# A change to a kernel

A Trainium2 kernel in Tile for eight cores. Each change is traced through the code before it is run; then its result is given, and at the end why.

## The inputs

From the reference program:

~~~python
D_MODEL = 1024
BATCH = 1
SEQ = 256
DEPTH = 1
MEM_LEN = 256
W_A = D_MODEL
A_CONV = 3
W_B = D_MODEL
B_CONV = 31
X_HEADS = 4
X_HEAD_DIM = D_MODEL // X_HEADS
W_X = X_HEADS * X_HEAD_DIM
N_BRANCH = 3
N_IN = 3 * W_A + 2 * W_B + W_X + N_BRANCH * D_MODEL
SPLITS = [W_A, 2 * W_A, 3 * W_A, 3 * W_A + 2 * W_B, 3 * W_A + 2 * W_B + W_X]
N_GROUPS = 4
EXPERTS_PER_GROUP = 8
N_EXPERTS = N_GROUPS * EXPERTS_PER_GROUP
TOP_K_IN_GROUP = 2
D_FF_EXPERT = D_MODEL // 2
EPS = 1e-6
kernel_name = "hybrid_gated_conv_xattn_hmoe"
_drawn_inputs = setup_float32
def setup_float32(seed: int = 0) -> dict:
    key = jax.random.key(0)
    ks = jax.random.split(key, 26)
    f32 = jnp.float32
    nrm = lambda k, shape, scale: jax.random.normal(k, shape, f32) * scale
    L, D = DEPTH, D_MODEL
    return {
        "x": nrm(ks[0], (BATCH, SEQ, D), 1.0),
        "mem": nrm(ks[1], (BATCH, MEM_LEN, D), 1.0),
        "mix_norm_g": 1.0 + nrm(ks[2], (L, D), 0.02),
        "mem_norm_g": 1.0 + nrm(ks[3], (L, D), 0.02),
        "w_in": nrm(ks[4], (L, D, N_IN), D ** -0.5),
        "b_gate": nrm(ks[5], (L, N_BRANCH * D), 0.02),
        "conv_a_w": nrm(ks[6], (L, A_CONV, W_A), A_CONV ** -0.5),
        "w_out_a": nrm(ks[7], (L, W_A, D), W_A ** -0.5),
        "b_glu": nrm(ks[8], (L, 2 * W_B), 0.02),
        "conv_b_w": nrm(ks[9], (L, B_CONV, W_B), B_CONV ** -0.5),
        "conv_b_b": nrm(ks[10], (L, W_B), 0.02),
        "ln_b_g": 1.0 + nrm(ks[11], (L, W_B), 0.02),
        "ln_b_b": nrm(ks[12], (L, W_B), 0.02),
        "w_out_b": nrm(ks[13], (L, W_B, D), W_B ** -0.5),
        "b_out_b": nrm(ks[14], (L, D), 0.02),
        "w_kv": nrm(ks[15], (L, D, 2 * W_X), D ** -0.5),
        "w_out_x": nrm(ks[16], (L, W_X, D), W_X ** -0.5),
        "w_o": nrm(ks[17], (L, D, D), D ** -0.5),
        "ffn_norm_g": 1.0 + nrm(ks[18], (L, D), 0.02),
        "w_group": nrm(ks[19], (L, D, N_GROUPS), D ** -0.5),
        "b_group": nrm(ks[20], (L, N_GROUPS), 0.01),
        "w_router": nrm(ks[21], (L, D, N_EXPERTS), D ** -0.5),
        "b_router": nrm(ks[22], (L, N_EXPERTS), 0.01),
        "w_gate_up": nrm(ks[23], (L, N_EXPERTS, D, 2 * D_FF_EXPERT), D ** -0.5),
        "w_down": nrm(ks[24], (L, N_EXPERTS, D_FF_EXPERT, D), D_FF_EXPERT ** -0.5),
        "final_norm_g": 1.0 + nrm(ks[25], (D,), 0.02),
    }
def setup_float32(seed=0):
    import zlib
    import numpy as np
    out = dict(_drawn_inputs(seed))
    spreads = {}
    factors = {'mem_norm_g': 8.0,
     'b_gate': 5.542,
     'b_glu': 2.888,
     'conv_b_b': 2.955,
     'ln_b_g': 28.153,
     'ln_b_b': 24.594,
     'b_out_b': 19.254,
     'b_group': 50.04,
     'b_router': 36.1,
     'final_norm_g': 7.851,
     'ffn_norm_g': 6.869}
    for name, (base, spread) in spreads.items():
        noise = np.random.default_rng([zlib.crc32(name.encode()), seed]).standard_normal(out[name].shape)
        drawn = base * np.exp(spread * noise) if base else spread * noise
        out[name] = jnp.asarray(drawn.astype(out[name].dtype))
    for name, factor in factors.items():
        out[name] = (out[name] * factor).astype(out[name].dtype)
    return out
def setup_inputs():
    return {k: jnp.asarray(v).astype(jnp.bfloat16) for k, v in setup_float32(0).items()}
~~~

## The kernel

This version passes the check below. Lines that stand in the diff are not repeated here, as marked.

~~~python
import concourse.bass as bass
from concourse import mybir
from concourse.masks import make_identity, make_upper_triangular
BF = mybir.dt.bfloat16
F16 = mybir.dt.float16
F32 = mybir.dt.float32
ALU = mybir.AluOpType
ACTF = mybir.ActivationFunctionType
AX = mybir.AxisListType
EPS = 1e-6
CAP = 64
BIG = 1e30
NT = 20
def input_shard_spec():
    eight = ("core_a", "core_b", "hbm")
    return {
        "w_gate_up": (None, eight, None, None),
        "w_down": (None, eight, None, None),
        "conv_b_w": (None, None, eight),
        "conv_a_w": (None, None, eight),
        "conv_b_b": (None, eight),
        "ln_b_g": (None, eight),
        "ln_b_b": (None, eight),
        "b_out_b": (None, eight),
        "w_out_a": (None, None, eight),
        "w_out_b": (None, None, eight),
        "w_out_x": (None, None, eight),
        "w_o": (None, None, eight),
        "w_group": (None, eight, None),
        "w_router": (None, eight, None),
    }
def kernel(tc, ins, outs):
    nc = tc.nc
    with (
        tc.sbuf_pool(name="moe", bufs=1) as mp,
        tc.sbuf_pool(name="keep", bufs=1) as kp,
# ... lines 37 to 43 stand in the diff
    out = outs[0]
    G = [list(range(8))]
    V, S, P, T, D = nc.vector, nc.scalar, nc.gpsimd, nc.tensor, nc.sync
    cur = []
    nbank = [0]
    def sb(shape, dt, name, tag=None, bufs=None):
        kw = {"bufs": bufs} if bufs else {}
# ... lines 51 to 57 stand in the diff
    cur.append(first.__enter__())
    raw = sb([128, 4, 1024], BF, "raw")
# ... lines 60 to 75 stand in the diff
    make_identity(nc, idb[:])
    P.dma_start(out=vsB[16:24], in_=rows128("mem_norm_g"))
# ... lines 78 to 84 stand in the diff
    warm = keep([128, 1], F32, "warm")
    S.activation(warm[:], zw[:, 0:1], ACTF.Tanh)
    pid = D.partition_id()
    pidt = T.partition_id()
# ... lines 89 to 109 stand in the diff
    w_av = wload("w_av", wi, c128, 128)
# ... lines 111 to 254 stand in the diff
    S.activation(thg[:], thg[:], ACTF.Tanh, bias=hb[:, 0:1], scale=0.5)
    V.tensor_tensor(vb[:], ps_v[:, 0:256], rB[:], ALU.mult)
    V.tensor_scalar(vb[:], vb[:], col(8), None, ALU.add)
    V.scalar_tensor_tensor(up[:, 30:286], thg[:], 1.0, vb[:], ALU.add, ALU.mult)
    u2 = sb([128, 2, 286], F16, "u2")
    S.copy(u2[:, 0], up[:])
# ... lines 261 to 294 stand in the diff
    st = sb([128, 4], F32, "st")
# ... lines 296 to 323 stand in the diff
    kk = sb([128, 2, 2, 256], F16, "kk")
# ... lines 325 to 336 stand in the diff
    lv = sb([128, 2], F32, "lv")
    V.tensor_tensor(lv[:], sr[:, 0:2], sr[:, 0:2], ALU.mult)
    V.tensor_tensor(lv[:], sr[:, 2:4], lv[:], ALU.subtract)
    V.tensor_scalar(lv[:], lv[:], 0.0, EPS, ALU.max, ALU.add)
    rsq(lv[:])
# ... lines 342 to 375 stand in the diff
    pr = sb([128, 2, 256], F16, "pr")
# ... lines 377 to 406 stand in the diff
        for m in range(2):
# ... lines 408 to 437 stand in the diff
    ps_yx = bank()
    XAv = XA[:].rearrange("p (d th) h (b t) -> p d b h th t", th=2, b=2)
    for h in range(2):
        for d in range(4):
            for b in range(2):
                T.matmul(ps_yx[:, 0:256], w_ox[:, 2 * d + b], XAv[:, d, b, h], start=(h == 0 and d == 0 and b == 0), stop=(h == 1 and d == 3 and b == 1))
    ps_ya = proj(w_oa, [A])
    mx_ = sb([128, 256], F32, "mx_", "k32")
    V.tensor_tensor(mx_[:], ps_yx[:, 0:256], sg[2][:], ALU.mult)
    V.tensor_tensor(mb[:], mb[:], mx_[:], ALU.add)
    ma = sb([128, 256], F32, "ma", "q32")
    V.tensor_tensor(ma[:], ps_ya[:, 0:256], sg[0][:], ALU.mult)
    V.tensor_tensor(ma[:], ma[:], mb[:], ALU.add)
# ... lines 451 to 478 stand in the diff
    ps_l = bank()
# ... lines 480 to 513 stand in the diff
    V.tensor_tensor(
        em[:].rearrange("p a (g e) -> p a g e", g=4),
        lg[:, :, 4:36].rearrange("p a (g e) -> p a g e", g=4),
        pen[:].unsqueeze(3).to_broadcast([128, 2, 4, 8]), ALU.add)
    top = sb([128, 2, 8], F32, "top")
    for a in range(2):
        V.max(top[:, a], em[:, a])
    mask = sb([128, 2, 32], F16, "mask")
    V.tensor_tensor(mask[:], em[:], top[:, :, 1:2].to_broadcast([128, 2, 32]), ALU.is_ge)
    ps_p = bank()
    T.matmul(ps_p[:, 0:32], ut[:], mask[:, 0], start=True, stop=True)
    T.matmul(ps_p[:, 32:64], ut[:], mask[:, 1], start=True, stop=False)
# ... lines 526 to 549 stand in the diff
    wsum = sb([128, 2], F32, "wsum")
    V.tensor_reduce(wsum[:], we[:], AX.X, ALU.add)
    V.tensor_tensor(wsum[:], wsum[:], gs[:], ALU.mult)
    V.reciprocal(wsum[:], wsum[:])
# ... lines 554 to 637 stand in the diff
~~~

## The check

Each version is built for the chip and then run in the instruction-level simulator with its race detector on. The run must end, and the outputs must be finite and agree with the reference within bounds. A version can fail by a data race, a semaphore race, a deadlock, NaN or inf, wrong values, a read of memory that it has not written, or a refusal by the build. The simulator fills memory that was never written with NaN and refuses most reads of bytes that still belong to an earlier tile. Tile gives a tile its slot at its first write; tiles of one tag take their slots in the order in which the code first writes them, while other ready work may be reordered; a deadlock over slots is found when the kernel is built.

## Change 1, to the kernel above

~~~diff
--- before.py
+++ after.py
@@ -37,7 +37,7 @@
         tc.psum_pool(name="ps", bufs=1) as pp,
     ):
         E = mybir.EngineType
-        with tc.manual_schedule(engines={E.PE, E.Activation, E.DVE}):
+        with tc.manual_schedule(engines={E.PE, E.Activation, E.DVE, E.Pool, E.SP}):
             body(tc, ins, outs, mp, kp, pp)
 def body(tc, ins, outs, mp, kp, pp):
     nc = tc.nc
@@ -51,7 +51,7 @@
         return cur[-1].tile(shape, dt, name=name, tag=tag or name, **kw)
     def keep(shape, dt, name):
         return kp.tile(shape, dt, name=name)
-    def bank(tag="mm", bufs=5, dt=F32):
+    def bank(tag="mm", bufs=6, dt=F32):
         nbank[0] += 1
         return pp.tile([128, 512 if dt == F32 else 1024], dt, name=f"b{nbank[0]}", tag=tag, bufs=bufs)
     first = tc.sbuf_pool(name="first", bufs=1)
@@ -60,16 +60,17 @@
     xt, mt = raw[:, 0:2], raw[:, 2:4]
     xs = ins["x"][0].rearrange("(a p) d -> p a d", p=128)
     ms = ins["mem"][0].rearrange("(a p) d -> p a d", p=128)
+    def rows128(nm):
+        return ins[nm][0].rearrange("(j p) -> j p", p=128)
     vsA = sb([8, 128], BF, "vsA")
     vsB = sb([55, 128], BF, "vsB")
     vsC = sb([39, 128], BF, "vsC")
     S.dma_start(out=xt[:, 0], in_=xs[:, 0])
-    S.dma_start(out=xt[:, 1], in_=xs[:, 1])
-    def rows128(nm):
-        return ins[nm][0].rearrange("(j p) -> j p", p=128)
-    D.dma_start(out=vsA[:], in_=rows128("mix_norm_g"))
+    D.dma_start(out=xt[:, 1], in_=xs[:, 1])
+    S.dma_start(out=vsA[:], in_=rows128("mix_norm_g"))
     D.dma_start(out=vsB[24:55], in_=ins["conv_b_w"][0])
-    D.dma_start(out=vsB[0:16], in_=rows128("b_glu"))
+    S.dma_start(out=vsB[0:16], in_=rows128("b_glu"))
+    D.dma_start(out=vsC[12:36], in_=rows128("b_gate"))
     neg = keep([128, 2], F32, "neg")
     P.memset(neg[:], -0.5)
     idb = keep([128, 128], BF, "idb")
@@ -78,7 +79,6 @@
     P.dma_start(out=vsC[0:8], in_=rows128("ffn_norm_g"))
     for i, nm in enumerate(("conv_b_b", "ln_b_g", "ln_b_b", "b_out_b")):
         P.dma_start(out=vsC[8 + i:9 + i], in_=ins[nm][:, :])
-    P.dma_start(out=vsC[12:36], in_=rows128("b_gate"))
     P.dma_start(out=vsC[36:39], in_=ins["conv_a_w"][0])
     zw = keep([128, 512], BF, "zw")
     V.memset(zw[:], 0.0)
@@ -89,21 +89,24 @@
     pidv = V.partition_id()
     wi = ins["w_in"][0].rearrange("(k p) n -> p k n", p=128)
     wkv = ins["w_kv"][0].rearrange("(k p) n -> p k n", p=128)
+    paced = []
+    def ld(o, i):
+        paced.append(D.dma_start(out=o, in_=i))
     def wload(name, src, off, n):
         t = sb([128, 8, n], BF, name)
-        D.dma_start(out=t[:], in_=src[:, :, bass.ds(off, n)])
+        ld(t[:], src[:, :, bass.ds(off, n)])
         return t
     def wload0(name):
         t = sb([128, 8, 128], BF, name)
-        D.dma_start(out=t[:], in_=ins[name][0].rearrange("(k p) n -> p k n", p=128))
+        ld(t[:], ins[name][0].rearrange("(k p) n -> p k n", p=128))
         return t
     c128 = pid * 128
     head = pid // 2
     w_gl = sb([128, 2, 8, 128], BF, "w_gl")
-    D.dma_start(out=w_gl[:, 0], in_=wi[:, :, bass.ds(c128 + 4096, 128)])
-    D.dma_start(out=w_gl[:, 1], in_=wi[:, :, bass.ds(c128 + 3072, 128)])
+    ld(w_gl[:, 0], wi[:, :, bass.ds(c128 + 4096, 128)])
+    ld(w_gl[:, 1], wi[:, :, bass.ds(c128 + 3072, 128)])
     w_gg, w_gv = w_gl[:, 0], w_gl[:, 1]
-    D.dma_start(out=mt, in_=ms)
+    ld(mt, ms)
     w_q = wload("w_q", wi, head * 256 + 5120, 256)
     w_k = wload("w_k", wkv, head * 256, 256)
     w_v = wload("w_v", wkv, head * 256 + 1024, 256)
@@ -111,144 +114,122 @@
     w_gc = wload("w_gc", wi, c128 + 2048, 128)
     w_gb = wload("w_gb", wi, c128 + 1024, 128)
     w_g = [wload(f"w_g{b}", wi, c128 + 6144 + 1024 * b, 128) for b in range(3)]
-    w_oa = wload0("w_out_a")
     w_ob = wload0("w_out_b")
     w_ox = wload0("w_out_x")
+    w_oa = wload0("w_out_a")
     w_o = wload0("w_o")
     xo = sb([128, 2, 128], BF, "xo")
     D.dma_start(out=xo[:], in_=xs[:, :, bass.ds(c128, 128)])
     wr = sb([128, 36], BF, "wr")
     D.dma_start(out=wr[:, 0:4], in_=ins["w_group"][0])
     D.dma_start(out=wr[:, 4:36], in_=ins["w_router"][0])
-    rows = keep([1, 1064], BF, "rows")
+    rows = keep([1, 296], BF, "rows")
     D.dma_start(out=rows[:, 0:4], in_=ins["b_group"][:, :])
     D.dma_start(out=rows[:, 4:36], in_=ins["b_router"][:, :])
-    D.dma_start(out=rows[:, 40:1064], in_=ins["final_norm_g"][:].unsqueeze(0))
-    gu, dn, moe_dmas = [], [], []
+    D.dma_start(out=rows[:, 40:168], in_=ins["final_norm_g"][:].unsqueeze(0)[:, bass.ds(c128, 128)])
+    D.dma_start(out=rows[:, 168:296], in_=ins["ffn_norm_g"][:, bass.ds(c128, 128)])
+    gu, dn = [], []
     for e in range(4):
         gu.append(mp.tile([128, 8, 1024], BF, name=f"gu{e}"))
         dn.append(mp.tile([128, 4, 1024], BF, name=f"dn{e}"))
-    def mload(dst, src, n):
-        for q in range(n):
-            moe_dmas.append(D.dma_start(out=dst[:, 2 * q:2 * q + 2], in_=src[:, 2 * q:2 * q + 2]))
-    for pr_ in range(2):
-        for e in (2 * pr_, 2 * pr_ + 1):
-            mload(gu[e], ins["w_gate_up"][0, e].rearrange("(k p) n -> p k n", p=128), 4)
-        for e in (2 * pr_, 2 * pr_ + 1):
-            mload(dn[e], ins["w_down"][0, e].rearrange("(k p) n -> p k n", p=128), 2)
+    for q in range(2):
+        for e in (2 * q, 2 * q + 1):
+            src = ins["w_gate_up"][0, e].rearrange("(k p) n -> p k n", p=128)
+            for i in range(4):
+                ld(gu[e][:, 2 * i:2 * i + 2], src[:, 2 * i:2 * i + 2])
+        for e in (2 * q, 2 * q + 1):
+            src = ins["w_down"][0, e].rearrange("(k p) n -> p k n", p=128)
+            for i in range(2):
+                ld(dn[e][:, 2 * i:2 * i + 2], src[:, 2 * i:2 * i + 2])
     dep = mybir.DependencyInfo(mybir.DependencyClass.Sync, mybir.DependencyReason.DATA)
-    for i in range(3, len(moe_dmas)):
-        tc.add_manual_dep(moe_dmas[i].ins, moe_dmas[i - 3].ins.name, dep, reason="pace")
+    for i in range(3, len(paced)):
+        tc.add_manual_dep(paced[i].ins, paced[i - 3].ins.name, dep, reason="pace")
     id32 = keep([128, 128], F32, "id32")
     make_identity(nc, id32[:])
     idf = keep([128, 128], F16, "idf")
     make_identity(nc, idf[:])
-    ones = keep([128, 128], F16, "ones")
-    P.memset(ones[:], 1.0)
-    onesb = keep([1, 128], BF, "onesb")
-    P.memset(onesb[:], 1.0)
-    up = sb([128, 286], F32, "up")
-    P.memset(up[:, 0:30], 0.0)
-    ga = sb([128, 258], F32, "ga")
-    P.memset(ga[:, 0:2], 0.0)
-    pay32 = keep([128, 2, 64], F32, "pay")
-    P.memset(pay32[:], 0.0)
-    fin32 = keep([128, 2, 68], F32, "fin")
-    P.memset(fin32[:], 0.0)
-    ut = keep([128, 128], F16, "ut")
-    make_upper_triangular(nc, ut[:], val=1.0, diag=False)
-    iot = keep([128, CAP], F32, "iot")
-    P.iota(iot[:], pattern=[[1, CAP]], base=1, channel_multiplier=0, allow_small_or_imprecise_dtypes=True)
     def rsq(t):
         P.tensor_tensor(t, t, neg[:], ALU.pow)
-    def gather(src, dst, pat="R p f -> S p R f"):
-        with tc.collective(replica_groups=G, shared_outs=[dst], sems=1) as cc:
-            (r,) = cc.sems
-            inc = cc.remote_dma_broadcast_einops(dst, src, remote_sem=r, repeat=pat)
-            cc.wait_inc(r, inc, acquire=[dst])
-    def gather2(srcs, dsts):
-        with tc.collective(replica_groups=G, shared_outs=[d[:] for d in dsts], sems=2) as cc:
-            rs_ = cc.sems
-            incs = [cc.remote_dma_broadcast_einops(d[:], s_, remote_sem=r, repeat="R p f -> S p R f") for s_, d, r in zip(srcs, dsts, rs_)]
-            for d, r, inc in zip(dsts, rs_, incs):
-                cc.wait_inc(r, inc, acquire=[d[:]])
-    wps = bank()
-    for i in range(5):
-        T.matmul(wps[:], zw[:, 0:128], zw[:], start=True, stop=True)
+    def collective(dsts):
+        cm = tc.collective(replica_groups=G, shared_outs=[d[:] for d in dsts], sems=len(dsts))
+        return cm, cm.__enter__()
+    def bcast(cc, i, src, dst, pat="R p f -> S p R f", **kw):
+        cc.wait_later = getattr(cc, "wait_later", [])
+        kw = kw or {"repeat": pat}
+        inc = cc.remote_dma_broadcast_einops(dst[:], src, remote_sem=cc.sems[i], **kw)
+        cc.wait_inc(cc.sems[i], inc, acquire=[dst[:]])
+    sta = sb([128, 8, 4], F32, "sta")
+    cm1, cc1 = collective([sta])
+    def burn(n, src=None):
+        ps = bank("tp", 2, BF)[:].bitcast(F32)
+        for i in range(n):
+            T.matmul(ps[:], zw[:, 0:128], zw[:], start=True, stop=True)
+    burn(5)
     ss = sb([128, 2], F32, "ss")
     junk = sb([128, 1024], BF, "junk")
     junk2 = sb([128, 1024], BF, "junk2", "mT")
     vt = keep([128, 68], F32, "vt")
+    vtr = keep([128, 40], F32, "vtr")
     vpa = bank()
     vpab = vpa[:].bitcast(BF)
     hb = keep([128, 32], F32, "hb")
+    dgs = sb([128, NT, 128], BF, "dgs")
     def col(i):
         return vt[:, i:i + 1]
+    def tr(ps, src, a):
+        for j in range(8):
+            T.transpose(ps[j % 2][:, (j // 2) * 256 + a * 128:(j // 2) * 256 + a * 128 + 128], src[:, a, j * 128:(j + 1) * 128], idb[:])
+    def split(ps, both, j, gc):
+        sl = ps[j % 2][:, (j // 2) * 256:(j // 2) * 256 + 256]
+        S.activation(both[:, 0, j], sl, ACTF.Copy, scale=col(gc + j))
+        V.scalar_tensor_tensor(both[:, 1, j], sl, col(gc + j), both[:, 0, j], ALU.mult, ALU.subtract)
+    def dg(eng, k):
+        if eng is S:
+            S.activation(dgs[:, k], idb[:], ACTF.Copy, scale=hb[:, 1 + k:2 + k])
+        else:
+            eng.tensor_scalar(dgs[:, k], idb[:], hb[:, 1 + k:2 + k], None, ALU.mult)
+    V.scalar_tensor_tensor(junk2[:], xt[:, 0], 1.0, xt[:, 0], ALU.mult, ALU.mult, accum_out=ss[:, 0:1])
+    S.activation(junk[:], xt[:, 1], ACTF.Square, accum_out=ss[:, 1:2])
+    xps = [bank("tp", 2, BF) for _ in range(2)]
     T.transpose(vpab[:, 0:8], vsA[:], idb[0:8, 0:8])
+    tr(xps, xt, 0)
+    tr(xps, xt, 1)
     T.transpose(vpab[:, 64:119], vsB[:], idb[0:55, 0:55])
     V.tensor_copy(vt[:, 0:8], vpab[:, 0:8])
-    V.scalar_tensor_tensor(junk2[:], xt[:, 0], 1.0, xt[:, 0], ALU.mult, ALU.mult, accum_out=ss[:, 0:1])
-    vtr = keep([128, 40], F32, "vtr")
+    rs = sb([128, 2], F32, "rs")
+    V.tensor_scalar(rs[:], ss[:], 1.0 / 1024, EPS, ALU.mult, ALU.add)
+    rsq(rs[:])
+    V.tensor_copy(vt[:, 10:41], vpab[:, 88:119])
     V.tensor_copy(vtr[:, 0:16], vpab[:, 64:80])
-    V.tensor_copy(vt[:, 41:49], vpab[:, 80:88])
-    V.tensor_copy(vt[:, 10:41], vpab[:, 88:119])
     V.tensor_copy(vt[:, 8:10], vtr[:, 0:16].rearrange("p (s c) -> p s c", c=8)[:, :, bass.ds(pidv, 1)].rearrange("p s c -> p (s c)"))
     V.tensor_scalar(hb[:], vt[:, 9:41], 0.5, None, ALU.mult)
-    dgs = sb([128, NT, 128], BF, "dgs")
-    for k in range(8):
-        V.tensor_scalar(dgs[:, k], idb[:], hb[:, 1 + k:2 + k], None, ALU.mult)
-    for k in range(NT - 4, NT):
-        P.tensor_scalar(dgs[:, k], idb[:], hb[:, 1 + k:2 + k], None, ALU.mult)
-    xps = [bank("tp", 2, BF) for _ in range(2)]
-    for a in range(2):
-        for j in range(8):
-            T.transpose(xps[j % 2][:, (j // 2) * 256 + a * 128:(j // 2) * 256 + a * 128 + 128], xt[:, a, j * 128:(j + 1) * 128], idb[:])
-    S.activation(junk[:], xt[:, 1], ACTF.Square, accum_out=ss[:, 1:2])
-    def split(ps, both, j, gc, eng):
-        sl = ps[j % 2][:, (j // 2) * 256:(j // 2) * 256 + 256]
-        S.activation(both[:, 0, j], sl, ACTF.Copy, scale=col(gc + j))
-        if eng is P:
-            t = cur[-1].tile([128, 256], F32, name="s32", tag="s32", bufs=2)
-            S.activation(t[:], sl, ACTF.Copy, scale=col(gc + j))
-            P.tensor_tensor(both[:, 1, j], t[:], both[:, 0, j], ALU.subtract)
-        else:
-            V.scalar_tensor_tensor(both[:, 1, j], sl, col(gc + j), both[:, 0, j], ALU.mult, ALU.subtract)
-    rs = sb([128, 2], F32, "rs")
+    V.tensor_copy(vt[:, 41:49], vpab[:, 80:88])
+    NP = NT // 2
+    for k in range(NT - NP, NT):
+        dg(P, k)
     xT = sb([128, 2, 8, 256], BF, "xT")
     ps_g, ps_v = bank(), bank()
-    def acc(ps, w, rhs, i, j, c0=0):
-        T.matmul(ps, w[:, j, c0:c0 + 128], rhs, start=(i == 0 and j == 0), stop=(i == 1 and j == 7))
     rB = sb([128, 256], F32, "rB")
     rp = bank()
     def spread(src, dst):
         for a in range(2):
             T.matmul(dst[:, a * 128:(a + 1) * 128], src[:, a:a + 1].to_broadcast([128, 128]), id32[:], start=True, stop=True)
     for j in range(8):
-        split(xps, xT, j, 0, V)
-        if j == 1:
-            V.tensor_scalar(rs[:], ss[:], 1.0 / 1024, EPS, ALU.mult, ALU.add)
-            rsq(rs[:])
+        split(xps, xT, j, 0)
         for i in range(2):
             for ps, w in ((ps_g, w_gg), (ps_v, w_gv)):
                 T.matmul(ps[:, 0:256], w[:, j, :], xT[:, i, j], start=(i == 0 and j == 0), stop=(i == 1 and j == 7))
         if j == 5:
             spread(rs, rp)
     S.copy(rB[:], rp[:, 0:256])
-    vpb = bank()
-    vpbb = vpb[:].bitcast(BF)
-    T.transpose(vpbb[:, 0:39], vsC[:], idb[0:39, 0:39])
-    V.tensor_copy(vt[:, 49:61], vpbb[:, 0:12])
-    V.tensor_copy(vt[:, 64:67], vpbb[:, 36:39])
-    V.tensor_copy(vtr[:, 0:24], vpbb[:, 12:36])
-    V.tensor_copy(vt[:, 61:64], vtr[:, 0:24].rearrange("p (s c) -> p s c", c=8)[:, :, bass.ds(pidv, 1)].rearrange("p s c -> p (s c)"))
-    V.tensor_copy(vt[:, 67:68], vt[:, 49:57][:, bass.ds(pidv, 1)])
-    for k in range(8, NT - 4):
-        V.tensor_scalar(dgs[:, k], idb[:], hb[:, 1 + k:2 + k], None, ALU.mult)
+    for k in range(NT - NP):
+        dg(S if k % 2 else V, k)
     mps = [bank("tp", 2, BF) for _ in range(2)]
-    for j in range(8):
-        for a in range(2):
-            T.transpose(mps[j % 2][:, (j // 2) * 256 + a * 128:(j // 2) * 256 + a * 128 + 128], mt[:, a, j * 128:(j + 1) * 128], idb[:])
+    tr(mps, mt, 0)
+    tr(mps, mt, 1)
     mT = sb([128, 2, 8, 256], BF, "mT")
+    up = sb([128, 286], F32, "up")
+    P.memset(up[:, 0:30], 0.0)
     thg = sb([128, 256], F32, "thg")
     vb = sb([128, 256], F32, "vb")
     V.tensor_tensor(thg[:], ps_g[:, 0:256], rB[:], ALU.mult)
@@ -261,34 +242,48 @@
     V.tensor_tensor(u2[:, 1], up[:], u2[:, 0], ALU.subtract)
     th = (pidt % 2) * 128
     thv = (pidv % 2) * 128
-    qps = [bank(), bank()]
-    def qproj(b, js):
-        for j in js:
+    ps_q = bank()
+    def qproj(b):
+        for j in range(8):
             for i in range(2):
-                T.matmul(qps[b][:, 0:128], w_q[:, j, b * 128:b * 128 + 128], xT[:, i, j, bass.ds(th, 128)], start=(i == 0 and j == 0), stop=(i == 1 and j == 7))
-    qproj(0, range(8))
-    qproj(1, range(4))
+                T.matmul(ps_q[:, b * 128:b * 128 + 128], w_q[:, j, b * 128:b * 128 + 128], xT[:, i, j, bass.ds(th, 128)], start=(i == 0 and j == 0), stop=(i == 1 and j == 7))
+    qproj(0)
+    qproj(1)
+    for j in range(8):
+        split(mps, mT, j, 41)
     ps_c = bank()
     for i in range(2):
         for k in range(NT):
             T.matmul(ps_c[:, 0:256], dgs[:, k], u2[:, i, k:k + 256], start=(i == 0 and k == 0), stop=(i == 1 and k == NT - 1))
+    vpb = bank()
+    vpbb = vpb[:].bitcast(BF)
+    T.transpose(vpbb[:, 0:39], vsC[:], idb[0:39, 0:39])
     cv = [sb([128, 256], F32, f"cv{i}") for i in range(2)]
-    V.tensor_scalar(cv[0][:], up[:, NT:NT + 256], hb[:, 1 + NT:2 + NT], col(57), ALU.mult, ALU.add)
-    V.tensor_scalar(cv[1][:], up[:, NT + 1:NT + 257], hb[:, 2 + NT:3 + NT], None, ALU.mult)
+    for i in range(2):
+        V.tensor_scalar(cv[i][:], up[:, NT + i:NT + i + 256], hb[:, 1 + NT + i:2 + NT + i], None, ALU.mult)
     for k in range(NT + 2, 31):
         c_ = cv[(k - NT) % 2]
         V.scalar_tensor_tensor(c_[:], up[:, k:k + 256], hb[:, 1 + k:2 + k], c_[:], ALU.mult, ALU.add)
-    V.tensor_tensor(cv[0][:], cv[0][:], cv[1][:], ALU.add)
-    V.tensor_tensor(cv[0][:], cv[0][:], ps_c[:, 0:256], ALU.add)
-    for j in range(8):
-        split(mps, mT, j, 41, V if j % 2 else P)
+    V.tensor_copy(vt[:, 49:61], vpbb[:, 0:12])
+    V.tensor_tensor(cv[1][:], cv[0][:], cv[1][:], ALU.add)
+    V.scalar_tensor_tensor(cv[0][:], ps_c[:, 0:256], col(57), cv[1][:], ALU.add, ALU.add)
     ssm = sb([128, 2], F32, "ssm")
     for a in range(2):
         S.activation(junk[:], mt[:, a], ACTF.Square, accum_out=ssm[:, a:a + 1])
     P.tensor_scalar(ssm[:], ssm[:], 1.0 / 1024, EPS, ALU.mult, ALU.add)
     rsq(ssm[:])
-    qproj(1, range(4, 8))
-    ps_ct = bank("ct", 1)
+    def proj(w, rhs, c0=0, ps=None, js=range(8)):
+        ps = ps or bank()
+        n = 8 * len(rhs)
+        for j in js:
+            for i, r in enumerate(rhs):
+                k = j * len(rhs) + i
+                T.matmul(ps[:, 0:256], w[:, j, c0:c0 + 128], r[:, j], start=(k == 0), stop=(k == n - 1))
+        return ps
+    mTs = [mT[:, 0], mT[:, 1]]
+    xTs = [xT[:, 0], xT[:, 1]]
+    k0 = proj(w_k, mTs, 0, js=range(4))
+    ps_ct = bank()
     for a in range(2):
         T.matmul(ps_ct[:, a * 128:(a + 1) * 128], cv[0][:, a * 128:(a + 1) * 128], id32[:], start=True, stop=True)
     ct = ps_ct[:, 0:256].rearrange("p (a c) -> p a c", a=2)
@@ -296,28 +291,18 @@
     V.tensor_reduce(st[:, 0:2], ct, AX.X, ALU.add)
     for a in range(2):
         S.activation(junk[:, 0:128], ct[:, a], ACTF.Square, accum_out=st[:, 2 + a:3 + a])
-    sta = sb([128, 8, 4], F32, "sta")
-    gather(st[:], sta[:])
-    def proj(w, rhs, c0=0):
-        ps = bank()
-        n = 8 * len(rhs)
-        for i, r in enumerate(rhs):
-            for j in range(8):
-                k = i * 8 + j
-                T.matmul(ps[:, 0:256], w[:, j, c0:c0 + 128], r[:, j], start=(k == 0), stop=(k == n - 1))
-        return ps
-    mTs = [mT[:, 0], mT[:, 1]]
-    xTs = [xT[:, 0], xT[:, 1]]
-    kps = [proj(w_k, mTs, 0)]
+    bcast(cc1, 0, st[:], sta)
+    cm1.__exit__(None, None, None)
+    proj(w_k, mTs, 0, k0, range(4, 8))
     rpm = bank()
     spread(ssm, rpm)
-    kps.append(proj(w_k, mTs, 128))
+    kps = [k0, proj(w_k, mTs, 128)]
     rBm = sb([128, 256], F32, "rBm")
     S.copy(rBm[:], rpm[:, 0:256])
     q32 = sb([128, 2, 128], F32, "q32")
     qq = sb([128, 2, 2, 128], F16, "qq")
     for b in range(2):
-        V.tensor_tensor(q32[:, b], qps[b][:, 0:128], rB[:, bass.ds(thv, 128)], ALU.mult)
+        V.tensor_tensor(q32[:, b], ps_q[:, b * 128:b * 128 + 128], rB[:, bass.ds(thv, 128)], ALU.mult)
     S.copy(qq[:, 0], q32[:])
     V.tensor_tensor(qq[:, 1], q32[:], qq[:, 0], ALU.subtract)
     k32 = sb([128, 2, 256], F32, "k32")
@@ -325,12 +310,20 @@
     for b in range(2):
         V.tensor_tensor(k32[:, b], kps[b][:, 0:256], rBm[:], ALU.mult)
         S.copy(kk[:, 0, b], k32[:, b])
+    for b in range(2):
         V.tensor_tensor(kk[:, 1, b], k32[:, b], kk[:, 0, b], ALU.subtract)
+    SG = [sb([128, 8, 256], F16, "SGh", "w_gl"), sb([128, 8, 256], F16, "SGl", "w_q")]
+    XA = sb([128, 8, 2, 256], F16, "XA", "raw")
+    XAf = XA[:].rearrange("p r h f -> p r (h f)")
+    A = sb([128, 8, 256], F16, "A")
+    cm2, cc2 = collective([SG[0], SG[1], XAf, A])
+    V.tensor_copy(vt[:, 64:67], vpbb[:, 36:39])
+    V.tensor_copy(vtr[:, 0:24], vpbb[:, 12:36])
+    V.tensor_copy(vt[:, 61:64], vtr[:, 0:24].rearrange("p (s c) -> p s c", c=8)[:, :, bass.ds(pidv, 1)].rearrange("p s c -> p (s c)"))
+    V.tensor_copy(vt[:, 67:68], vt[:, 49:57][:, bass.ds(pidv, 1)])
     half = keep([128, 5], F32, "half")
-    P.tensor_scalar(half[:, 0:2], vt[:, 58:60], 0.5, None, ALU.mult)
-    P.tensor_scalar(half[:, 2:5], vt[:, 61:64], 0.5, None, ALU.mult)
-    gw = keep([128, 36], F32, "gw")
-    P.tensor_scalar(gw[:], wr[:], col(67), None, ALU.mult)
+    V.tensor_scalar(half[:, 0:2], vt[:, 58:60], 0.5, None, ALU.mult)
+    V.tensor_scalar(half[:, 2:5], vt[:, 61:64], 0.5, None, ALU.mult)
     sr = sb([128, 4], F32, "sr")
     V.tensor_reduce(sr[:], sta[:].rearrange("p r f -> p f r"), AX.X, ALU.add)
     V.tensor_scalar(sr[:], sr[:], 1.0 / 1024, None, ALU.mult)
@@ -342,34 +335,24 @@
     nu = sb([128, 2, 128], F32, "nu")
     for a in range(2):
         V.tensor_scalar(nu[:, a], ct[:, a], sr[:, a:a + 1], lv[:, a:a + 1], ALU.subtract, ALU.mult)
-    vps = []
-    for a in range(2):
+    ps_s = bank()
+    HL = ((0, 0), (0, 1), (1, 0))
+    n = 0
+    for h1, h2 in HL:
+        for b in range(2):
+            T.matmul(ps_s[:, 0:256], qq[:, h1, b], kk[:, h2, b], start=(n == 0), stop=(n == 5))
+            n += 1
+    def vproj(a):
         ps = bank()
         for i in range(2):
             for j in range(8):
                 T.matmul(ps[:, 0:256], mT[:, i, j, a * 128:(a + 1) * 128], w_v[:, j, :], start=(i == 0 and j == 0), stop=(i == 1 and j == 7))
-        vps.append(ps)
-        if a == 0:
-            ps_s = bank()
-            HL = ((0, 0), (0, 1), (1, 0))
-            n = 0
-            for b in range(2):
-                for h1, h2 in HL:
-                    T.matmul(ps_s[:, 0:256], qq[:, h1, b], kk[:, h2, b], start=(n == 0), stop=(n == 5))
-                    n += 1
+        return ps
+    vps = [vproj(0)]
     ps_n = bank()
     for a in range(2):
         T.matmul(ps_n[:, a * 128:(a + 1) * 128], nu[:, a], id32[:], start=True, stop=True)
-    lth = sb([128, 256], F32, "lth", "thg")
-    S.activation(lth[:], ps_n[:, 0:256], ACTF.Tanh, bias=half[:, 1:2], scale=half[:, 0:1])
-    ls = sb([128, 256], F32, "ls", "vb")
-    V.tensor_scalar(ls[:], ps_n[:, 0:256], half[:, 0:1], half[:, 1:2], ALU.mult, ALU.add)
-    V.scalar_tensor_tensor(ls[:], lth[:], 1.0, ls[:], ALU.add, ALU.mult)
-    sp = sb([128, 2, 256], F16, "sp")
-    S.copy(sp[:, 0], ls[:])
-    V.tensor_tensor(sp[:, 1], ls[:], sp[:, 0], ALU.subtract)
-    SG = [sb([128, 8, 256], F16, "SGh", "w_gl"), sb([128, 8, 256], F16, "SGl", "w_q")]
-    gather2([sp[:, 0], sp[:, 1]], SG)
+    vps.append(vproj(1))
     mx = sb([128, 1], F32, "mx")
     sm = sb([128, 1], F32, "sm")
     pe = sb([128, 256], F32, "pe")
@@ -377,30 +360,35 @@
     V.tensor_reduce(mx[:], ps_s[:, 0:256], AX.X, ALU.max)
     V.tensor_scalar(mx[:], mx[:], -0.0625, None, ALU.mult)
     S.activation(pe[:], ps_s[:, 0:256], ACTF.Exp, bias=mx[:], scale=0.0625, accum_out=sm[:])
+    lth = sb([128, 256], F32, "lth", "thg")
+    S.activation(lth[:], ps_n[:, 0:256], ACTF.Tanh, bias=half[:, 1:2], scale=half[:, 0:1])
+    ls = sb([128, 256], F32, "ls", "vb")
     V.reciprocal(sm[:], sm[:])
     V.tensor_scalar(pe[:], pe[:], sm[:], None, ALU.mult)
     S.copy(pr[:, 0], pe[:])
     V.tensor_tensor(pr[:, 1], pe[:], pr[:, 0], ALU.subtract)
+    V.tensor_scalar(ls[:], ps_n[:, 0:256], half[:, 0:1], half[:, 1:2], ALU.mult, ALU.add)
+    V.scalar_tensor_tensor(ls[:], lth[:], 1.0, ls[:], ALU.add, ALU.mult)
+    sp = sb([128, 2, 256], F16, "sp")
+    S.copy(sp[:, 0], ls[:])
+    V.tensor_tensor(sp[:, 1], ls[:], sp[:, 0], ALU.subtract)
+    bcast(cc2, 0, sp[:, 0], SG[0])
+    bcast(cc2, 1, sp[:, 1], SG[1])
     vv = sb([128, 2, 2, 256], F16, "vv")
     for a in range(2):
         S.activation(vv[:, a, 0], vps[a][:, 0:256], ACTF.Copy, scale=ssm[:, a:a + 1])
         V.scalar_tensor_tensor(vv[:, a, 1], vps[a][:, 0:256], ssm[:, a:a + 1], vv[:, a, 0], ALU.mult, ALU.subtract)
     ps_av = proj(w_av, xTs)
-    ps_gc = proj(w_gc, xTs)
     pst = bank("tp", 2, F16)
     for h in range(2):
         for m in range(2):
             c = (2 * h + m) * 128
             T.transpose(pst[:, c:c + 128], pr[:, h, m * 128:(m + 1) * 128], idf[:])
     pT = sb([128, 2, 2, 128], F16, "pT")
-    pTf = pT[:].rearrange("p h m t -> p (h m t)")
-    S.copy(pTf[:], pst[:, 0:512])
-    rB2 = sb([128, 256], F32, "rB2", "s32", 2)
-    P.tensor_tensor(rB2[:], rB[:], rB[:], ALU.mult)
-    av = sb([128, 256], F32, "av", "k32")
-    V.tensor_tensor(av[:], ps_av[:, 0:256], rB2[:], ALU.mult)
-    V.tensor_tensor(ga[:, 2:258], ps_gc[:, 0:256], av[:], ALU.mult)
-    ps_gb = proj(w_gb, xTs)
+    S.copy(pT[:].rearrange("p h m t -> p (h m t)"), pst[:, 0:512])
+    rB2 = sb([128, 256], F32, "rB2")
+    V.tensor_tensor(rB2[:], rB[:], rB[:], ALU.mult)
+    ps_gc = proj(w_gc, xTs)
     ps_x = bank()
     for b in range(2):
         n = 0
@@ -408,30 +396,39 @@
             for h1, h2 in HL:
                 T.matmul(ps_x[:, b * 128:(b + 1) * 128], vv[:, m, h1, b * 128:(b + 1) * 128], pT[:, h2, m], start=(n == 0), stop=(n == 5))
                 n += 1
+    av = sb([128, 256], F32, "av", "k32")
+    V.tensor_tensor(av[:], ps_av[:, 0:256], rB2[:], ALU.mult)
     xb = sb([128, 2, 256], F16, "xb")
     S.copy(xb[:, 0], ps_x[:, 0:256])
     V.tensor_tensor(xb[:, 1], ps_x[:, 0:256], xb[:, 0], ALU.subtract)
-    XA = sb([128, 8, 2, 256], F16, "XA", "raw")
-    gather(xb[:].rearrange("p h f -> p (h f)"), XA[:].rearrange("p r h f -> p r (h f)"))
+    bcast(cc2, 2, xb[:].rearrange("p h f -> p (h f)"), XAf)
+    ga = sb([128, 258], F32, "ga")
+    P.memset(ga[:, 0:2], 0.0)
+    V.tensor_tensor(ga[:, 2:258], ps_gc[:, 0:256], av[:], ALU.mult)
+    ps_gb = proj(w_gb, xTs)
     ca_ = sb([128, 256], F32, "ca_", "cv1")
     V.tensor_scalar(ca_[:], ga[:, 0:256], col(64), None, ALU.mult)
     for k in (1, 2):
         V.scalar_tensor_tensor(ca_[:], ga[:, k:k + 256], col(64 + k), ca_[:], ALU.mult, ALU.add)
-    gbr = sb([128, 256], F32, "gbr", "q32")
-    V.scalar_tensor_tensor(gbr[:], ps_gb[:, 0:256], 1.0 / 64, rB[:], ALU.mult, ALU.mult)
+    V.scalar_tensor_tensor(ca_[:], ca_[:], 1.0 / 64, rB[:], ALU.mult, ALU.mult)
     ab = sb([128, 256], F16, "ab")
-    V.tensor_tensor(ab[:], gbr[:], ca_[:], ALU.mult)
-    A = sb([128, 8, 256], F16, "A", "w_k")
-    gather(ab[:], A[:])
+    V.tensor_tensor(ab[:], ps_gb[:, 0:256], ca_[:], ALU.mult)
+    bcast(cc2, 3, ab[:], A)
+    cm2.__exit__(None, None, None)
     sg = []
-    for b in range(3):
+    for b in (1, 2, 0):
         ps = proj(w_g[b], xTs)
         t = sb([128, 256], F32, f"sg{b}")
         V.tensor_tensor(t[:], ps[:, 0:256], rB[:], ALU.mult)
         S.activation(t[:], t[:], ACTF.Tanh, bias=half[:, 2 + b:3 + b], scale=0.5)
         c = 32.0 if b == 0 else 0.5
-        P.tensor_scalar(t[:], t[:], c, c, ALU.mult, ALU.add)
+        S.activation(t[:], t[:], ACTF.Copy, scale=c, bias=c)
         sg.append(t)
+    sg = [sg[2], sg[0], sg[1]]
+    M = [sb([128, 8, 256], F16, "Mh", "mT"), sb([128, 8, 256], F16, "Ml", "w_v")]
+    Z1 = keep([128, 8, 74], F32, "Z1")
+    Z = keep([128, 8, 256], BF, "Z")
+    cm3, cc3 = collective([M[0], M[1], Z1, Z])
     ps_yb = proj(w_ob, SG)
     mb = sb([128, 256], F32, "mb", "cv1")
     V.scalar_tensor_tensor(mb[:], ps_yb[:, 0:256], col(60), sg[1][:], ALU.add, ALU.mult)
@@ -451,28 +448,35 @@
     mg = sb([128, 2, 256], F16, "mg", "rBm")
     S.copy(mg[:, 0], ma[:])
     V.tensor_tensor(mg[:, 1], ma[:], mg[:, 0], ALU.subtract)
-    M = [sb([128, 8, 256], F16, "Mh", "mT"), sb([128, 8, 256], F16, "Ml", "w_v")]
-    gather2([mg[:, 0], mg[:, 1]], M)
-    bias_ps = bank()
-    T.matmul(bias_ps[:, 0:36], onesb[:], rows[:, 0:36], start=True, stop=True)
-    rbias = keep([128, 36], F32, "rbias")
-    S.copy(rbias[:], bias_ps[:, 0:36])
-    fg = keep([128, 1024], F32, "fg")
-    for h in range(2):
-        fp = bank()
-        T.matmul(fp[:], onesb[:], rows[:, 40 + 512 * h:552 + 512 * h], start=True, stop=True)
-        S.copy(fg[:, 512 * h:512 * h + 512], fp[:])
+    bcast(cc3, 0, mg[:, 0], M[0])
+    bcast(cc3, 1, mg[:, 1], M[1])
+    onesb = keep([1, 128], BF, "onesb")
+    P.memset(onesb[:], 1.0)
+    ones = keep([128, 128], F16, "ones")
+    P.memset(ones[:], 1.0)
+    ut = keep([128, 128], F16, "ut")
+    make_upper_triangular(nc, ut[:], val=1.0, diag=False)
+    iot = keep([128, CAP], F32, "iot")
+    P.iota(iot[:], pattern=[[1, CAP]], base=1, channel_multiplier=0, allow_small_or_imprecise_dtypes=True)
+    rw_ps = bank()
+    T.matmul(rw_ps[:, 0:296], onesb[:], rows[:], start=True, stop=True)
+    rw = keep([128, 296], F32, "rw")
+    S.copy(rw[:], rw_ps[:, 0:296])
+    rbias, fg, ng = rw[:, 0:36], rw[:, 40:168], rw[:, 168:296]
+    gw = keep([128, 36], F32, "gw")
+    V.tensor_scalar(gw[:], wr[:], col(67), None, ALU.mult)
     ps_w = bank()
     for a in range(2):
         T.matmul(ps_w[:, a * 128:(a + 1) * 128], xo[:, a], idb[:], start=(a == 0), stop=False, skip_group_check=True)
+    ps_t = bank()
+    for a in range(2):
+        T.matmul(ps_t[:, a * 128:(a + 1) * 128], idb[:], xo[:, a], start=(a == 0), stop=False, skip_group_check=True)
+    burn(5)
     for h in range(2):
         for r in range(8):
             T.matmul(ps_w[:, 0:256], w_o[:, r], M[h][:, r], start=False, stop=(h == 1 and r == 7), skip_group_check=True)
     nT = sb([128, 256], F32, "nT", "nu")
     S.copy(nT[:], ps_w[:, 0:256])
-    ps_t = bank()
-    for a in range(2):
-        T.matmul(ps_t[:, a * 128:(a + 1) * 128], idb[:], xo[:, a], start=(a == 0), stop=False, skip_group_check=True)
     for a in range(2):
         for r in range(8):
             T.matmul(ps_t[:, a * 128:(a + 1) * 128], M[0][:, r, a * 128:(a + 1) * 128], w_o[:, r], start=False, stop=(a == 1 and r == 7), skip_group_check=True)
@@ -480,34 +484,35 @@
     for a in range(2):
         T.matmul(ps_l[:, a * 64:a * 64 + 36], nT[:, a * 128:(a + 1) * 128], gw[:], start=True, stop=True)
     jk = sb([128, 128], F32, "jk", "vb")
-    for a in range(2):
-        S.activation(jk[:], ps_t[:, a * 128:(a + 1) * 128], ACTF.Square, accum_out=pay32[:, a, 36:37])
-    V.tensor_copy(pay32[:, :, 0:36], ps_l[:, 0:128].rearrange("p (a f) -> p a f", a=2)[:, :, 0:36])
+    pay = keep([128, 2, 37], F32, "pay")
+    for a in range(2):
+        S.activation(jk[:], ps_t[:, a * 128:(a + 1) * 128], ACTF.Square, accum_out=pay[:, a, 36:37])
+    V.tensor_copy(pay[:, :, 0:36], ps_l[:, 0:128].rearrange("p (a f) -> p a f", a=2)[:, :, 0:36])
+    bcast(cc3, 2, pay[:].rearrange("p a f -> p (a f)"), Z1)
     xnew = keep([128, 2, 128], F32, "xnew")
     V.tensor_copy(xnew[:].rearrange("p a f -> p (a f)"), ps_t[:, 0:256])
-    zx = keep([128, 2, 128], F16, "zx")
-    V.tensor_copy(zx[:], xnew[:])
+    zx = keep([128, 2, 128], BF, "zx")
+    V.tensor_tensor(zx[:], xnew[:], ng.unsqueeze(1).to_broadcast([128, 2, 128]), ALU.mult)
+    bcast(cc3, 3, zx[:].rearrange("p a f -> p (a f)"), Z)
+    cm3.__exit__(None, None, None)
     first.__exit__(None, None, None)
     second = tc.sbuf_pool(name="second", bufs=1, reuse_waits="tile")
     cur.append(second.__enter__())
-    Z1 = sb([128, 8, 128], F32, "Z1")
-    gather(pay32[:].rearrange("p a f -> p (a f)"), Z1[:])
-    Z = sb([128, 8, 256], F16, "Z")
-    gather(zx[:].rearrange("p a f -> p (a f)"), Z[:])
     L = sb([128, 2, 37], F32, "L")
-    V.tensor_reduce(L[:], Z1[:].rearrange("p r (a f) -> p a f r", a=2)[:, :, 0:37, :], AX.X, ALU.add)
+    V.tensor_reduce(L[:], Z1[:].rearrange("p r (a f) -> p a f r", a=2), AX.X, ALU.add)
     rz = sb([128, 2], F32, "rz")
     V.tensor_scalar(rz[:], L[:, :, 36], 1.0 / 1024, EPS, ALU.mult, ALU.add)
     rsq(rz[:])
     lg = sb([128, 2, 36], F32, "lg")
     for a in range(2):
-        V.scalar_tensor_tensor(lg[:, a], L[:, a, 0:36], rz[:, a:a + 1], rbias[:], ALU.mult, ALU.add)
+        V.scalar_tensor_tensor(lg[:, a], L[:, a, 0:36], rz[:, a:a + 1], rbias, ALU.mult, ALU.add)
+    Zs = sb([128, 2, 8, 128], BF, "Zs")
+    for a in range(2):
+        S.activation(Zs[:, a], Z[:, :, a * 128:(a + 1) * 128], ACTF.Copy, scale=rz[:, a:a + 1])
     gm = sb([128, 2], F32, "gm")
     V.tensor_reduce(gm[:], lg[:, :, 0:4], AX.X, ALU.max)
     gd = sb([128, 2, 4], F32, "gd")
     V.tensor_tensor(gd[:], lg[:, :, 0:4], gm[:].unsqueeze(2).to_broadcast([128, 2, 4]), ALU.subtract)
-    ge = sb([128, 2, 4], F32, "ge")
-    S.activation(ge[:], gd[:], ACTF.Exp)
     pen = sb([128, 2, 4], F32, "pen")
     V.tensor_scalar(pen[:], gd[:], 0.0, -BIG, ALU.is_lt, ALU.mult)
     em = sb([128, 2, 32], F32, "em")
@@ -526,24 +531,24 @@
     T.matmul(ps_p[:, 32:64], ones[:], mask[:, 0], start=False, stop=True)
     wd = sb([128, 2, 32], F32, "wd")
     V.tensor_tensor(wd[:], em[:], top[:, :, 0:1].to_broadcast([128, 2, 32]), ALU.subtract)
-    we = sb([128, 2, 32], F32, "we")
-    S.activation(we[:], wd[:], ACTF.Exp)
     pown = sb([128, 2, 4], F32, "pown")
     po = pidv * 4
     V.scalar_tensor_tensor(pown[:], ps_p[:, 0:64].rearrange("p (a e) -> p a e", a=2)[:, :, bass.ds(po, 4)], 1.0, mask[:, :, bass.ds(po, 4)], ALU.add, ALU.mult)
-    sel = sb([128, 2, 4 * CAP], F16, "sel")
-    for e in range(4):
-        for a in range(2):
-            V.tensor_scalar(sel[:, a, e * CAP:(e + 1) * CAP], iot[:], pown[:, a, e:e + 1], rz[:, a:a + 1], ALU.is_equal, ALU.mult)
+    sel = sb([128, 2, 4, CAP], BF, "sel")
+    iotb = iot[:].unsqueeze(1).to_broadcast([128, 4, CAP])
+    for a in range(2):
+        V.tensor_tensor(sel[:, a], iotb, pown[:, a].unsqueeze(2).to_broadcast([128, 4, CAP]), ALU.is_equal)
+    ge = sb([128, 2, 4], F32, "ge")
+    S.activation(ge[:], gd[:], ACTF.Exp)
+    we = sb([128, 2, 32], F32, "we")
+    S.activation(we[:], wd[:], ACTF.Exp)
     zg = sb([128, 8, 4 * CAP], BF, "zg")
-    for r in range(8):
+    for r2 in range(4):
         ps = bank()
-        for a in range(2):
-            T.matmul(ps[:, 0:256], Z[:, r, a * 128:a * 128 + 128], sel[:, a], start=(a == 0), stop=(a == 1))
-        if r % 2:
-            V.tensor_scalar(zg[:, r], ps[:, 0:256], col(49 + r), None, ALU.mult)
-        else:
-            S.activation(zg[:, r], ps[:, 0:256], ACTF.Copy, scale=col(49 + r))
+        for r in range(2):
+            for a in range(2):
+                T.matmul(ps[:, r * 256:(r + 1) * 256], Zs[:, a, 2 * r2 + r], sel[:, a].rearrange("p e c -> p (e c)"), start=(a == 0), stop=(a == 1))
+        (V.tensor_copy if r2 % 2 else S.copy)(zg[:, 2 * r2:2 * r2 + 2].rearrange("p r c -> p (r c)"), ps[:])
     gs = sb([128, 2], F32, "gs")
     V.tensor_reduce(gs[:], ge[:], AX.X, ALU.add)
     V.tensor_tensor(we[:], we[:], mask[:], ALU.mult)
@@ -554,84 +559,94 @@
     V.tensor_scalar(wsum[:], wsum[:], 0.5, None, ALU.mult)
     comb = sb([128, 2, 4], F32, "comb")
     V.tensor_tensor(comb[:], we[:, :, bass.ds(po, 4)], wsum[:].unsqueeze(2).to_broadcast([128, 2, 4]), ALU.mult)
-    selw = sb([128, 2, 4 * CAP], F16, "selw")
-    for e in range(4):
-        for a in range(2):
-            V.tensor_scalar(selw[:, a, e * CAP:(e + 1) * CAP], iot[:], pown[:, a, e:e + 1], comb[:, a, e:e + 1], ALU.is_equal, ALU.mult)
-    swT = sb([128, 2, 256], F16, "swT")
-    gps = []
-    for q in range(2):
-        pg, pu = bank(), bank()
-        gps.append((pg, pu))
-        for n, ps in enumerate((pg, pu)):
-            for k in range(8):
-                for i in range(2):
-                    e = 2 * q + i
-                    T.matmul(ps[i * 64:(i + 1) * 64, :], zg[:, k, e * CAP:(e + 1) * CAP], gu[e][:, k, n * 512:(n + 1) * 512], start=(k == 0), stop=(k == 7))
-        if q == 0:
-            pw = bank("tp", 2, F16)
-            for a in range(2):
-                for s in range(2):
-                    T.transpose(pw[:, s * 256 + a * 128:s * 256 + a * 128 + 128], selw[:, a, s * 128:(s + 1) * 128], idf[:])
-            S.copy(swT[:].rearrange("p s t -> p (s t)"), pw[:, 0:512])
-    hTs = []
-    for q in range(2):
-        pg, pu = gps[q]
+    selw = sb([128, 2, 4, CAP], BF, "selw")
+    for a in range(2):
+        V.tensor_tensor(selw[:, a], sel[:, a], comb[:, a].unsqueeze(2).to_broadcast([128, 4, CAP]), ALU.mult)
+    Y = sb([128, 8, 256], BF, "Y")
+    F = sb([128, 8, 130 * 2], BF, "F")
+    F32v = F[:].bitcast(F32)
+    cm4, cc4 = collective([Y, F32v])
+    swT = sb([128, 2, 256], BF, "swT")
+    def gate_up(q, n):
+        ps = bank()
+        for k in range(8):
+            for i in range(2):
+                e = 2 * q + i
+                T.matmul(ps[i * 64:(i + 1) * 64, :], zg[:, k, e * CAP:(e + 1) * CAP], gu[e][:, k, n * 512:(n + 1) * 512], start=(k == 0), stop=(k == 7))
+        return ps
+    def act1(q, pg):
         tg = sb([128, 512], F32, f"tg{q}")
         S.activation(tg[:], pg[:], ACTF.Tanh, scale=0.5)
         V.scalar_tensor_tensor(tg[:], tg[:], 1.0, pg[:], ALU.add, ALU.mult)
+        return tg
+    def act2(q, tg, pu):
         h_ = sb([128, 512], BF, f"h{q}")
         V.tensor_tensor(h_[:], tg[:], pu[:], ALU.mult)
+        return h_
+    def hT_(q, h_):
         ph = bank("tp", 2, BF)
         for k in range(4):
             T.transpose(ph[:, k * 128:(k + 1) * 128], h_[:, k * 128:(k + 1) * 128], idb[:])
         hT = sb([128, 4, 128], BF, f"hT{q}")
         S.copy(hT[:].rearrange("p k s -> p (k s)"), ph[:, 0:512])
-        hTs.append(hT)
-    ysb = []
-    for q in range(2):
-        yb = sb([128, 1024], F16, f"yb{q}")
+        return hT
+    def down(q, hT):
+        yb = sb([128, 1024], BF, f"yb{q}")
         for n in range(2):
             ps = bank()
             for k in range(4):
                 for i in range(2):
-                    T.matmul(ps[i * 64:(i + 1) * 64, :], hTs[q][:, k, i * 64:(i + 1) * 64], dn[2 * q + i][:, k, n * 512:(n + 1) * 512], start=(k == 0), stop=(k == 3))
+                    T.matmul(ps[i * 64:(i + 1) * 64, :], hT[:, k, i * 64:(i + 1) * 64], dn[2 * q + i][:, k, n * 512:(n + 1) * 512], start=(k == 0), stop=(k == 3))
             (S.copy if n else V.tensor_copy)(yb[:, n * 512:(n + 1) * 512], ps[:])
-        ysb.append(yb)
+        return yb
+    pg0 = gate_up(0, 0)
+    tg0 = act1(0, pg0)
+    pu0 = gate_up(0, 1)
+    pw = bank("tp", 2, BF)
+    for a in range(2):
+        for s in range(2):
+            T.transpose(pw[:, s * 256 + a * 128:s * 256 + a * 128 + 128], selw[:, a].rearrange("p e c -> p (e c)")[:, s * 128:(s + 1) * 128], idb[:])
+    S.copy(swT[:].rearrange("p s t -> p (s t)"), pw[:, 0:512])
+    h0 = act2(0, tg0, pu0)
+    pg1 = gate_up(1, 0)
+    tg1 = act1(1, pg1)
+    pu1 = gate_up(1, 1)
+    hT0 = hT_(0, h0)
+    h1 = act2(1, tg1, pu1)
+    y0 = down(0, hT0)
+    hT1 = hT_(1, h1)
+    y1 = down(1, hT1)
+    ysb = [y0, y1]
     Pt = sb([128, 8, 2, 128], BF, "Pt")
+    pcs = {}
     for a in range(2):
         for n in range(2):
-            ps = bank()
+            pcs[a, n] = bank()
             for q in range(2):
-                T.matmul(ps[:], swT[:, q, a * 128:(a + 1) * 128], ysb[q][:, n * 512:(n + 1) * 512], start=(q == 0), stop=(q == 1))
-            (S.copy if n else V.tensor_copy)(Pt[:, 4 * n:4 * n + 4, a], ps[:].rearrange("p (r f) -> p r f", r=4))
-    Y = sb([128, 8, 256], BF, "Y")
-    with tc.collective(replica_groups=G, shared_outs=[Y[:]], sems=1) as cc:
-        (r_,) = cc.sems
-        inc = cc.remote_dma_broadcast_einops(Y[:], Pt[:].rearrange("p s a f -> p s (a f)"), remote_sem=r_, rearrange="R p S f -> S p R f")
-        cc.wait_inc(r_, inc, acquire=[Y[:]])
-    fin = fin32[:].bitcast(BF)
+                T.matmul(pcs[a, n][:], swT[:, q, a * 128:(a + 1) * 128], ysb[q][:, n * 512:(n + 1) * 512], start=(q == 0), stop=(q == 1))
+            (S.copy if n else V.tensor_copy)(Pt[:, 4 * n:4 * n + 4, a], pcs[a, n][:].rearrange("p (r f) -> p r f", r=4))
+    bcast(cc4, 0, Pt[:].rearrange("p s a f -> p s (a f)"), Y, rearrange="R p S f -> S p R f")
+    fin = keep([128, 130 * 2], BF, "fin")
+    fin32 = fin[:].bitcast(F32)
     xf = sb([128, 2, 128], F32, "xf")
     fj = sb([128, 128], F32, "fj")
     psf = bank()
     for r in range(8):
         T.matmul(psf[:, 0:256], idb[:], Y[:, r], start=(r == 0), stop=(r == 7))
     V.tensor_tensor(xf[:].rearrange("p a f -> p (a f)"), psf[:, 0:256], xnew[:].rearrange("p a f -> p (a f)"), ALU.add)
-    V.tensor_copy(fin[:, :, 0:128], xf[:])
-    for a in range(2):
-        S.activation(fj[:], xf[:, a], ACTF.Square, accum_out=fin32[:, a, 64:65])
-    F32t = sb([128, 8, 136], F32, "F")
-    F = F32t[:].bitcast(BF)
-    gather(fin32[:].rearrange("p a f -> p (a f)"), F32t[:])
+    V.tensor_tensor(fin[:, 0:256].rearrange("p (a f) -> p a f", a=2), xf[:], fg.unsqueeze(1).to_broadcast([128, 2, 128]), ALU.mult)
+    for a in range(2):
+        S.activation(fj[:], xf[:, a], ACTF.Square, accum_out=fin32[:, 128 + a:129 + a])
+    bcast(cc4, 1, fin32, F32v)
+    cm4.__exit__(None, None, None)
     fs = sb([128, 2], F32, "fs")
-    V.tensor_reduce(fs[:], F32t[:].rearrange("p r (a f) -> p a f r", a=2)[:, :, 64, :], AX.X, ALU.add)
+    V.tensor_reduce(fs[:], F32v[:, :, 128:130].rearrange("p r a -> p a r"), AX.X, ALU.add)
     V.tensor_scalar(fs[:], fs[:], 1.0 / 1024, EPS, ALU.mult, ALU.add)
     rsq(fs[:])
     ov = out[0].rearrange("(a p) d -> p a d", p=128)
-    ob = sb([128, 2, 1024], BF, "ob")
-    for a in range(2):
-        V.scalar_tensor_tensor(
-            ob[:, a].rearrange("p (r f) -> p r f", r=8), F[:, :, a * 136:a * 136 + 128], fs[:, a:a + 1],
-            fg[:].rearrange("p (r f) -> p r f", r=8), ALU.mult, ALU.mult)
-        D.dma_start(out=ov[:, a], in_=ob[:, a])
+    ob = [sb([128, 8, 128], BF, f"ob{a}") for a in range(2)]
+    S.activation(ob[0][:], F[:, :, 0:128], ACTF.Copy, scale=fs[:, 0:1])
+    V.tensor_scalar(ob[1][:], F[:, :, 128:256], fs[:, 1:2], None, ALU.mult)
+    D.dma_start(out=ov[:, 1], in_=ob[1][:].rearrange("p r f -> p (r f)"))
+    S.dma_start(out=ov[:, 0], in_=ob[0][:].rearrange("p r f -> p (r f)"))
     second.__exit__(None, None, None)
~~~

### Trace

1. Hunks in order.
- The manual schedule adds Pool and SP.
- `bank` goes from 5 to 6 buffers, and the `ct` tag disappears.
- Startup DMAs move between queues.
- Weight loads go through `ld` and are paced three apart.
- `rows` becomes [1, 296].
- Collectives are grouped as cm1 to cm4, with `bcast` doing send and wait.
- `burn`, `tr`, `split` and `dg` are new or changed; `s32` is dropped.
- `ps_q` holds both query blocks; `k0` is built in two halves.
- `A` loses the tag `w_k`; `rB2` gets its own tag.
- `rw` replaces `rbias` and `fg`.
- `Z1` and `Z` move to `keep`; `pay`, `zx` and `fin` are resized or retyped.
- The expert stage becomes functions. The output is two tiles.

2. PSUM total. There were 5 `mm`, 2 `tp` and 1 `ct`. There are now 6 `mm` and 2 `tp`. That is 8 banks of 2 KiB, which is all of them.

3. Can the `mm` slots lock? At k1's first write the live tiles are `ps_q` (until `q32`), `vpb` (until `vpbb[:, 12:36]` is copied), `k0`, `ps_ct` (until `nu`), `rpm` and k1. That is six, and `ps_c` was freed by the `cv[0]` sum that `ps_ct` needs. At `ps_gc` the candidates are `ps_s`, `ps_n`, `vps0`, `vps1`, `ps_av` and `ps_gc`, again six. At the end there are four `pcs`, then `psf`. The `tp` uses follow as burn, `xps`, `mps`, `pst`, burn, `pw`, `ph`, with the readers of each pair ahead of the next pair. No cycle is found.

4. Accumulation groups. `ps_q` block 0 finishes all 16 matmuls before block 1 starts, so clearing the written bits costs nothing: as the Trainium skill says for PSUM, the clear leaves data in place. The two halves of each zg bank likewise run in sequence. `k0` pauses after j=3 while `ps_ct` writes another bank, and j=4 resumes with `start` false.

5. Collective order. `bcast` sends and then waits: `cc.wait_inc(cc.sems[i], inc, acquire=[dst[:]])`. Each core issues the same sequence, and each source (`st`, `sp`, `xb`, `ab`, `mg`, `pay`, `zx`, `Pt`, `fin`) is formed from earlier code. `onesb` is set after the M waits, yet mg does not need it. Each destination has its own index in `sems`. The printed lines show no circular wait.

6. Reused tags. SGh takes `w_gl` and SGl takes `w_q`; their matmuls precede cm2. `raw` was last read by the squares and transposes. Mh takes `mT`, last read by `vproj(1)`; Ml takes `w_v`. Each old reader stands before the collective opens.

7. Constants. `vsC` receives rows 0:8, 8:12, 12:36 and 36:39, all before its transpose. `col(57)` comes from `vt[:, 49:61]`, copied before the `cv[0]` sum. `ng` and `fg` are the core's own 128 columns and multiply its own `xnew` and `xf`, so folding the norms in before the gather is algebraically the same.

8. Is all of `rows` written? DMAs write 0:4, 4:36, 40:168 and 168:296. Columns 36 to 39 have no writer. The new matmul is `T.matmul(rw_ps[:, 0:296], onesb[:], rows[:], start=True, stop=True)`, which reads them; the old one stopped at 36. Those columns would feed only `rw_ps[:, 36:40]` and `rw[:, 36:40]`. The slices used skip those columns, so outputs stay clean, but the read itself is of unwritten bytes. This is a certain fault if the program reaches execution.

9. Does SBUF fit? `A` unshared and `Z`, `Z1` in `keep` all grow. Bytes per partition:
- mp: 4·16384 + 4·8192 = 98,304.
- first, inputs and weights: raw 8192, vectors 768, w_gl 4096, q/k/v 12,288, av/gc/gb 6144, w_g 6144, four output weights 8192, xo and wr 584. Sum 46,408.
- first, up to `xT`: sta and the small statistics about 384, junk 2048, mT 8192, dgs 5120, xT 8192. Running sum 70,344.
- first, conv and attention: rB 1024, up 1144, thg and vb 2048, u2 1144, cv 2048, q32, qq and rBm 3072, k32 and kk 4096, A 4096. Running sum 89,016.
- first, the rest: nu, pe and pr 3072, sp 1024, vv 2048, pT, rB2 and xb 3072, ga 1032, ab 512, sg 3072. Sum 102,848.
- keep: neg, idb, zw and warm 1344; rows 592; id32 and idf 768; vt, vtr, hb and half 592; Z1 2368; Z 4096; onesb, ones, ut and iot 1024; rw 1184; gw and pay 440; xnew, zx and fin 2056. Sum 14,464.
The total is 215,616, before small padding.

10. Against the limit: the Trainium skill gives 224 KiB active less 16 KiB of DMA scratch, about 208 KiB, or 212,992. The total is about 2,624 over.
As a cross-check, the earlier version lacks the separate `A` (4096) but has `s32` twice in place of `rB2`, so its first pool is 99,776. Its keep, with rows 2128, fg 4096, rbias 144, pay 512, fin 544 and no Z or Z1, is 12,832. Its total is 210,912, which fits by 2,080. The change adds 4,704, more than that margin. `first` stays open until after Z1 and Z are written, and `kp`, `mp` and `first` coexist, so nothing shares these bytes.

11. `second` is smaller than `first`. Its largest pieces are Zs, zg, Y, F, Pt and ob at about 4 KiB each, tg and yb at 2 KiB, so it does not set the peak.

12. Ranking. The space overflow would be met at build, before any instruction runs. The skill's figure is approximate, so it carries some doubt. Should the build find room, the read of `rows[:, 36:40]` would be met in simulation as unwritten memory or NaN. The forecast is a build refusal for lack of SBUF.

Verdict before the run: the build refuses it (chance of passing: 4 in 100).

### Result

The version was refused by the build.

~~~text
ValueError: Not enough space for pool "first" with 100.5 kb per partition, max_allocated=0 in MemoryType.SB. There was 97.625 kb per partition left
Pool allocated at kernel.py:72
~~~

## Why change 1 failed

Another version passed the same check. Against the failing version:

~~~diff
--- before.py
+++ after.py
@@ -124,6 +124,7 @@
     D.dma_start(out=wr[:, 0:4], in_=ins["w_group"][0])
     D.dma_start(out=wr[:, 4:36], in_=ins["w_router"][0])
     rows = keep([1, 296], BF, "rows")
+    P.memset(rows[:, 32:40], 0.0)
     D.dma_start(out=rows[:, 0:4], in_=ins["b_group"][:, :])
     D.dma_start(out=rows[:, 4:36], in_=ins["b_router"][:, :])
     D.dma_start(out=rows[:, 40:168], in_=ins["final_norm_g"][:].unsqueeze(0)[:, bass.ds(c128, 128)])
@@ -315,7 +316,7 @@
     SG = [sb([128, 8, 256], F16, "SGh", "w_gl"), sb([128, 8, 256], F16, "SGl", "w_q")]
     XA = sb([128, 8, 2, 256], F16, "XA", "raw")
     XAf = XA[:].rearrange("p r h f -> p r (h f)")
-    A = sb([128, 8, 256], F16, "A")
+    A = sb([128, 8, 256], F16, "A", "w_k")
     cm2, cc2 = collective([SG[0], SG[1], XAf, A])
     V.tensor_copy(vt[:, 64:67], vpbb[:, 36:39])
     V.tensor_copy(vtr[:, 0:24], vpbb[:, 12:36])
~~~

The build ran out of SBUF. `A = sb([128, 8, 256], F16, "A")` dropped the tag `w_k`, so `A` gets its own slot of 8·256·2 = 4,096 bytes instead of reusing the slot of `w_k`, which is the same size. The change's other effects on space nearly cancel: `Z`, `Z1` and `rw` add 7,648 bytes to `keep`, and the smaller `rows`, `pay` and `fin` and the loss of `fg`, `rbias` and the double `s32` give most of that back, for a net growth of about 600 bytes.

The message gives the rule: pool `first` needs 100.5 kb per partition and 97.625 kb is left, so it is 2.875 KiB (2,944 bytes) over. Adding the printed tiles of `first`, each rounded up to 32 bytes, gives 102,912 bytes, exactly 100.5 KiB. The remainder belongs to `moe` and `keep`, which stay open at the same time.

The repair `A = sb([128, 8, 256], F16, "A", "w_k")` brings `first` to 98,816 bytes (96.5 KiB), leaving 1,152 bytes free. This is a cure: the readers of `w_k`, the two key projections, stand in the code before the collective that writes `A`. The earlier passing kernel was protected by the same tag, in `A = sb([128, 8, 256], F16, "A", "w_k")`. The build refuses this version, so no program exists and nothing reaches a chip.

The trace in hindsight. The forecast was right. Steps 9 and 10 decided it. Recounted, `first` is 102,664 bytes unpadded, and rounding each tile to 32 adds 248 to give the message's 102,912. The trace's 102,848 already held 184 of that rounding, in its 384 for `sta` and the small statistics, and missed only 64, in `wr`, `up`, `u2` and `ga`. The message's overrun is 2,944 bytes against the trace's 2,624 "before small padding".

Step 5 is false. It says `bcast` "sends and then waits" and that `onesb` is set "after the M waits". By default `cc.wait_inc` only declares a coming count and holds no engine; later accesses to the acquired buffers wait, and the `onesb` memset is not one of them, so here it is not held by the M counts.

Step 8's unwritten `rows[:, 36:40]` was real in the code, though not run here. The passing version writes those columns with `P.memset(rows[:, 32:40], 0.0)`.

To carry over. When a change gives a tile its own slot instead of a shared tag, or moves tiles into a pool that stays open, add up in bytes every pool open at the same time, including 32-byte rounding, and compare with the space left.
